# A change to a kernel

A Trainium2 kernel in raw Bass. Each change is traced through the code before it is run; then its result is given, and at the end why.

## The inputs

From the reference program:

~~~python
D_MODEL = 1024
BATCH = 1
SEQ = 1024
DEPTH = 1
DEC_BATCH = 8
DEC_SEQ = 4
PAST_LEN = 4096
PAGE_SIZE = 128
MIX_WIDTH = D_MODEL
N_ATT_HEADS = 4
ATT_HEAD_DIM = MIX_WIDTH // (4 * N_ATT_HEADS)
ATT_V_DIM = 2 * ATT_HEAD_DIM
ATT_WIDTH = N_ATT_HEADS * ATT_V_DIM
QK_WIDTH = N_ATT_HEADS * 2 * ATT_HEAD_DIM
CONV_WIDTH = MIX_WIDTH - ATT_WIDTH
CONV_K = 3
PROJ_WIDTH = 2 * QK_WIDTH + ATT_WIDTH + 3 * CONV_WIDTH
NUM_BUCKETS = 32
MAX_DISTANCE = 128
PEER_HEADS = 8
PEER_N_KEYS = 128
PEER_N_EXPERTS = PEER_N_KEYS * PEER_N_KEYS
PEER_TOPK = 16
PEER_KEY_DIM = 256
PEER_HALF = PEER_KEY_DIM // 2
PEER_BLOCK = 128
QUERY_BLOCK = 128
LN_EPS = 1e-5
DEEPNORM_ALPHA = (2.0 * DEPTH) ** 0.25
DEEPNORM_BETA = (8.0 * DEPTH) ** -0.25
kernel_name = "hybrid_diffattn_shortconv_peer_decode_step"
~~~

The reference program's inputs, by name, type and shape:

~~~text
x_prompt: float32 [1, 1024, 1024]
x_sample: float32 [8, 4, 1024]
cache_k: float32 [1, 320, 128, 4, 2, 64]
cache_v: float32 [1, 320, 128, 4, 128]
state_conv: float32 [1, 8, 2, 512]
page_table: int32 [8, 32]
c_prompt: float32 [1, 1024]
c_sample: float32 [8, 1024]
rel_bias: float32 [32, 4]
w_ada: float32 [1, 1024, 6144]
b_ada: float32 [1, 6144]
w_in: float32 [1, 1024, 3072]
lambda_q1: float32 [1, 64]
lambda_k1: float32 [1, 64]
lambda_q2: float32 [1, 64]
lambda_k2: float32 [1, 64]
subln_w: float32 [1, 128]
conv_w: float32 [1, 3, 512]
w_out: float32 [1, 1024, 1024]
ln1_g: float32 [1, 1024]
ln1_b: float32 [1, 1024]
w_pq: float32 [1, 1024, 2048]
sub_keys: float32 [1, 8, 2, 128, 128]
peer_u: float32 [1, 16384, 1024]
peer_v: float32 [1, 16384, 1024]
ln2_g: float32 [1, 1024]
ln2_b: float32 [1, 1024]
~~~

## The kernel

This version passes the check below. Parts that the changes do not touch are left out, as marked.

~~~python
import math
from contextlib import ExitStack
import numpy as np
import concourse.bass as bass
from concourse import mybir
F32 = mybir.dt.float32
U32 = mybir.dt.uint32
I32 = mybir.dt.int32
ALU = mybir.AluOpType
ACT = mybir.ActivationFunctionType
AX = mybir.AxisListType.X
ds = bass.ds
P = 128
D = 1024
KD = D // P
SEQ = 1024
TILES = SEQ // P
NB, NT = 8, 4
NS = NB * NT
NC = 1 + NB
H, DH, DV = 4, 64, 128
AW = H * DV
PAGES = 32
POOL = 320
PAST = PAGES * P
CONV = 3
BUCKETS, MAX_DIST = 32, 128
PH, PK, TOPK = 8, 128, 16
HP = 2 * PH
# ... lines 30 to 34 left out
BANK = 512
STRIP = SEQ + BANK
TOEP = STRIP + P - 1
TAIL = P + NT
# ... lines 39 to 41 left out
def take(eng, sem, n=1):
    eng.wait_ge(sem, n)
    eng.sem_inc(sem, -n)
class Steps:
    def __init__(self, eng, sem):
        self.eng, self.sem, self.n = eng, sem, 0
# ... lines 48 to 50 left out
    def done(self):
        self.eng.wait_ge(self.sem, self.n)
    def reset(self):
        if self.n:
            self.done()
            self.eng.sem_inc(self.sem, -self.n)
            self.n = 0
    def tell(self, *sems):
        self.done()
        for s in sems:
            self.eng.sem_inc(s, 1)
# ... lines 62 to 65 left out
def build(nc, A):
    with ExitStack() as top:
# ... lines 68 to 75 left out
        def sbuf(stack, name, shape, dt=F32):
            return stack.enter_context(nc.sbuf_tensor("sb_" + name, shape, dt))
        psum = top.enter_context(nc.psum_tensor("psum", [P, 8, BANK], F32))
# ... lines 79 to 82 left out
        ident = sbuf(top, "ident", [P, P])
        ones = sbuf(top, "ones", [P, P])
# ... lines 85 to 97 left out
                tensors |= dict(qT=sbuf(att, "qT", [P, H, SEQ + NS]), kT=sbuf(att, "kT", [P, H, SEQ + NS]),
                                v=sbuf(att, "v", [P, TILES + 1, AW]))
# ... lines 100 to 103 left out
                sample_attention(**tensors)
                end_stage()
            mix(**tensors)
            end_stage()
        peer(**tensors)
def condition(nc, A, sem, sbuf, psum, mod_dram, ident, sel, ones, modT, lam, eps, **_):
# ... lines 110 to 116 stand in the diff
        cT = sbuf(st, "cT", [P, KD, NC])
        lq = sbuf(st, "lq", [1, 4, DH])
        lw = sbuf(st, "lw", [1, 8])
        consts, w_land, w_free = sem("consts"), [sem(f"w_ada_land{u}") for u in range(SL)], [sem(f"w_ada_free{u}") for u in range(SL)]
        silu, cT_psum, cT_sbuf = sem("silu"), sem("cT_psum"), sem("cT_sbuf")
        m_psum, m_free = [sem(f"m_psum{u}") for u in range(2)], [sem(f"m_free{u}") for u in range(2)]
        mod_ready, modT_psum, lam_exp, lam_arg, lam_bc, lam_row = (sem("mod_ready"), sem("modT_psum"), sem("lam_exp"),
                                                                  sem("lam_arg"), sem("lam_bc"), sem("lam_row"))
        dve_c, act_c, ones_ready, mod_stored = sem("dve_c"), sem("act_c"), sem("ones_ready"), sem("mod_stored")
        w_v = A["w_ada"][0].rearrange("(k p) n -> p k n", p=P)
        with nc.Block() as block:
            @block.sync
            def _(sp):
                sp.dma_start(c[0:1, :], A["c_prompt"]).then_inc(consts, 16)
# ... lines 131 to 149 stand in the diff
                with act.Fori(0, NBLK // 6) as i:
                    for n in range(6):
                        take(act, m_psum[n % 2])
                        act.sem_inc(w_free[n % SL], 1)
                        nc.scalar.copy(mod[:, ds((i * 6 + n) * BANK, BANK)], psum[0:NC, n % 2, :]).then_inc(m_free[n % 2], 1)
                act.wait_ge(lam_arg, 1)
# ... lines 156 to 162 stand in the diff
                ins.then_inc(cT_psum, 1)
                pe.wait_ge(cT_sbuf, 1)
                pe.wait_ge(ones_ready, 1)
                for u in range(SL):
                    pe.sem_inc(w_free[u], 1)
                for u in range(2):
                    pe.sem_inc(m_free[u], 1)
# ... lines 170 to 180 stand in the diff
                pe.sem_inc(mod_ready, 1)
                for q, kind in enumerate((SHIFT1, SCALE1)):
                    for k in range(KD):
                        ins = nc.tensor.transpose(psum[:, 3, (q * KD + k) * NC:(q * KD + k + 1) * NC],
                                                  mod[:, kind * D + k * P:kind * D + (k + 1) * P], ident[0:NC, 0:NC])
                ins.then_inc(modT_psum, 1)
                pe.wait_ge(lam_row, 1)
                nc.tensor.matmul(psum[:, 4, 0:1], ones[0:1, :], lw[:, 4:5], start=True, stop=True).then_inc(lam_bc, 1)
            @block.vector
            def _(dve):
                step = Steps(dve, dve_c)
# ... lines 192 to 198 stand in the diff
                step.tell(lam_arg)
                dve.wait_ge(lam_exp, 1)
                step(nc.vector.tensor_tensor(lw[:, 5:6], lw[:, 2:3], lw[:, 3:4], ALU.subtract))
                step.done()
                step(nc.vector.tensor_scalar(lw[:, 4:5], lw[:, 5:6], LAM_INIT, None, ALU.add))
                step.tell(lam_row)
                dve.wait_ge(modT_psum, 1)
                for q in range(2):
                    step(nc.vector.tensor_scalar(modT[:, q], psum[:, 3, q * KD * NC:(q + 1) * KD * NC].rearrange(
                        "p (k c) -> p k c", k=KD), float(q % 2), None, ALU.add))
# ... lines 209 to 212 left out
def project(nc, A, sem, sbuf, psum, ident, modT, qT, kT, v, o_convT, **_):
    with ExitStack() as outer, ExitStack() as st:
# ... lines 215 to 221 left out
        S = {n: sem("pj_" + n) for n in names}
# ... lines 223 to 233 left out
        def tiles(eng, body):
# ... lines 235 to 237 left out
            body(0, None)
        with nc.Block() as block:
            @block.sync
            def _(sp):
                sp.dma_start(w[:, :, 0:2 * AW], w_v[:, :, 0:2 * AW]).then_inc(S["w_land"], 16)
                sp.dma_start(w[:, :, 2 * AW:3 * AW], w_v[:, :, 2 * AW:3 * AW]).then_inc(S["w_land"], 16)
                def body(u, t):
                    take(sp, D2["x_free"][u])
                    if t is None:
                        sp.dma_start(x[0:NS, u, :], xs).then_inc(D2["x_land"][u], 16)
# ... lines 248 to 256 stand in the diff
                    pe.sem_inc(D2["x_free"][u], 1)
                pe.wait_ge(S["w_land"], 32)
                def body(u, t):
                    n = NS if t is None else P
                    take(pe, D2["x_land"][u], 16)
                    take(pe, D2["xT_free"][0])
                    for k in range(KD):
                        ins = nc.tensor.transpose(psum[:, k // 4, (k % 4) * P:(k % 4) * P + n],
                                                  x[0:n, u, k * P:(k + 1) * P], ident[0:n, 0:n])
# ... lines 266 to 281 left out
            def _(act):
# ... lines 283 to 285 left out
                def body(u, t):
                    n = NS if t is None else P
                    at = SEQ if t is None else t * P
# ... lines 289 to 303 left out
                    else:
                        act.dma_start(flat(k_out[:, ds(t, 1), :]), qk[:, u, AW:2 * AW]).then_inc(D2["stored"][u], 16)
                        act.dma_start(flat(v_out[:, ds(t, 1), :]), vo[:, u, :]).then_inc(D2["stored"][u], 16)
# ... lines 307 to 319 left out
            def _(dve):
                step = Steps(dve, dve_c)
                dve.sem_inc(D2["xT_free"][0], 1)
                def body(u, t):
# ... lines 324 to 346 left out
def conv(nc, A, sem, sbuf, psum, hT, o_convT):
    with ExitStack() as st:
# ... lines 349 to 359 left out
        small, stored = sem("cv_small"), sem("cv_stored")
# ... lines 361 to 367 left out
        with nc.Block() as block:
            @block.sync
            def _(sp):
                with nc.allow_non_contiguous_dma("small"):
                    for j in range(CONV):
                        sp.dma_start(cw[:, :, j], A["conv_w"][0, j].rearrange("(c p) -> p c", p=P)).then_inc(small, 16)
                    for b in range(NB):
                        for r in range(2):
                            sp.dma_start(pre[:, :, b, r], A["state_conv"][0, b, r].rearrange("(c p) -> p c", p=P)).then_inc(small, 16)
                with sp.Fori(0, H) as c:
                    for j in range(3):
                        take(sp, free[j])
                        sp.dma_start(w[:, j], w_v[:, :, ds(c * P + COL[j], P)]).then_inc(land[j], 16)
# ... lines 381 to 387 left out
                sp.wait_ge(stored, 16 * 2 * (1 + NB))
            @block.tensor
            def _(pe):
                for j in range(3):
                    pe.sem_inc(free[j], 1)
                with pe.Fori(0, H) as c:
                    for part, (at, n) in enumerate(PARTS):
                        take(pe, psum_free)
                        for j in range(3):
                            if part == 0:
                                take(pe, land[j], 16)
                            for k in range(KD):
                                ins = nc.tensor.matmul(where(part, j), w[:, j, k, :], hT[:, k, at:at + n],
                                                       start=(k == 0), stop=(k == KD - 1))
                        ins.then_inc(psum_ready, 1)
            @block.scalar
            def _(act):
                with act.Fori(0, H) as c:
                    for part, (at, n) in enumerate(PARTS):
                        take(act, psum_ready)
                        if part == 2:
                            for j in range(3):
                                act.sem_inc(free[j], 1)
                        take(act, gc_free)
                        nc.scalar.copy(gc[:, at:at + n], where(part, 0)).then_inc(gc_ready, 1)
            @block.vector
            def _(dve):
# ... lines 415 to 417 left out
                dve.wait_ge(small, 16 * (CONV + 2 * NB))
                step(nc.vector.memset(z[:, 0:2], 0.0))
                step.reset()
                with dve.Fori(0, H) as c:
                    step(nc.vector.tensor_copy(cwc[:], flat(cw[:, ds(c, 1), :])))
                    step(nc.vector.tensor_copy(zs[:, :, 0:2], pre[:, ds(c, 1)].rearrange("p a b r -> p (a b) r")))
                    for part, (at, n) in enumerate(PARTS):
# ... lines 425 to 429 left out
                        else:
                            split = lambda ap: ap.rearrange("p (b t) -> p b t", t=NT)
# ... lines 432 to 450 left out
def prompt_attention(nc, A, sem, sbuf, psum, toep_dram, ident, ones, lam, qT, kT, v, o_att, **_):
    with ExitStack() as st:
        strip = sbuf(st, "strip", [P, H, STRIP])
        toeplitz(nc, A, sem, sbuf, psum, toep_dram, strip)
        q_now = sbuf(st, "q_now", [P, H, P])
        bias = sbuf(st, "bias_now", [P, H, SEQ])
# ... lines 457 to 459 left out
        mx, nmx = sbuf(st, "row_max", [P, 2, 2]), sbuf(st, "neg_max", [P, 2, 2])
        z, rz = sbuf(st, "row_sum", [P, 2, 2]), sbuf(st, "row_scale", [P, 2])
        names = ("staged_pe staged_dve stage_free s_ready s_free e_ready p_ready w_ready w_free wT_psum wT_free wT_ready "
                 "o_ready o_free").split()
        T = {n: sem("at_" + n) for n in names}
# ... lines 465 to 469 left out
        with nc.Block() as block:
            @block.gpsimd
            def _(pool):
                step = Steps(pool, pool_c)
                def body(t, nb):
                    take(pool, T["stage_free"])
                    step(nc.gpsimd.tensor_copy(q_now[:], qT[:, :, ds(t * P, P)]))
                    step(nc.gpsimd.tensor_copy(bias[:, :, 0:nb * BANK], strip[:, :, ds(SEQ - t * P, nb * BANK)]))
                    step.tell(T["staged_pe"], T["staged_dve"])
                    step.reset()
                tiles(pool, body)
            @block.tensor
            def _(pe):
                pe.sem_inc(T["s_free"], 1)
                pe.sem_inc(T["w_free"], 1)
                pe.sem_inc(T["wT_free"], 1)
                pe.sem_inc(T["o_free"], 1)
                def scores(h, nb):
# ... lines 488 to 492 left out
                    ins.then_inc(T["s_ready"], 1)
                def values(h, nb):
# ... lines 495 to 508 left out
                def body(t, nb):
                    take(pe, T["staged_pe"])
                    scores(0, nb)
                    for h in range(H):
                        if h + 1 < H:
                            scores(h + 1, nb)
                        values(h, nb)
                tiles(pe, body)
            @block.vector
            def _(dve):
# ... lines 519 to 545 left out
                def body(t, nb):
                    take(dve, T["staged_dve"])
                    biased(0, nb)
                    for h in range(H):
                        if h + 1 < H:
                            biased(h + 1, nb)
                        combined(h, nb)
                    step.reset()
                tiles(dve, body)
            @block.scalar
            def _(act):
                step = Steps(act, act_c)
                def exps(h, nb):
                    take(act, T["e_ready"])
                    u = h % 2
                    for m in range(2):
                        step(nc.scalar.activation(e[:, u, m, 0:nb * BANK], e[:, u, m, 0:nb * BANK], ACT.Exp,
                                                  bias=nmx[:, u, m:m + 1], accum_out=z[:, u, m:m + 1]))
# ... lines 564 to 569 left out
                def body(t, nb):
                    exps(0, nb)
                    for h in range(H):
                        if h + 1 < H:
                            exps(h + 1, nb)
                        turned(h, nb)
                    take(act, T["o_ready"])
                    step(nc.scalar.copy(flat(o_att[:, ds(t, 1), :]), psum[:, 6, :]))
                    step.tell(T["o_free"])
                    step.reset()
                tiles(act, body)
def toeplitz(nc, A, sem, sbuf, psum, toep_dram, strip):
    with ExitStack() as st:
# ... lines 583 to 586 left out
        land, out, back, wide, ps, pf, ev = (sem("tp_" + n) for n in "land out back wide psum free rows".split())
        dve_c = sem("tp_dve")
        cuts = [(a, min(BANK, TOEP - a)) for a in range(0, TOEP, BANK)]
        with nc.Block() as block:
            @block.sync
            def _(sp):
                sp.dma_start(rel[0:BUCKETS, :], A["rel_bias"]).then_inc(land, 16)
                sp.dma_start(hot[:], A["const_onehot"]).then_inc(land, 16)
                for h in range(H):
                    sp.wait_ge(ev, h + 1)
                    sp.dma_start(toep_dram[h], rows[:, h, :]).then_inc(out, 16)
                sp.wait_ge(out, 16 * H)
                for h in range(H):
                    f = toep_dram[h].rearrange("q m -> (q m)")[P - 1:P - 1 + P * (TOEP - 1)]
                    sp.dma_start(strip[:, h, :], f.rearrange("(q m) -> q m", q=P)[:, 0:STRIP]).then_inc(back, 16)
                sp.wait_ge(back, 16 * H)
            @block.tensor
            def _(pe):
                pe.wait_ge(wide, 1)
                pe.wait_ge(land, 32)
                for h in range(H):
                    if h >= 2:
                        pe.wait_ge(ev, h - 1)
                    for n, (a, w) in enumerate(cuts):
                        ins = nc.tensor.matmul(psum[:, 4 * (h % 2) + n, 0:w], relw[:, h, :], hot[:, a:a + w], start=True, stop=True)
                    ins.then_inc(ps, 1)
            @block.vector
            def _(dve):
                step = Steps(dve, dve_c)
                step(nc.vector.memset(rel[BUCKETS:BUCKETS + 1, :], MASKED))
                dve.wait_ge(land, 32)
                step.done()
                step(nc.vector.tensor_copy(relw[:], over(rel[:], P)))
                step.tell(wide)
            @block.scalar
            def _(act):
                for h in range(H):
                    act.wait_ge(ps, h + 1)
                    f = psum[:, 4 * (h % 2):4 * (h % 2) + 4, :].rearrange("p b n -> p (b n)")[:, 0:TOEP]
                    nc.scalar.copy(rows[:, h, :], f).then_inc(ev, 1)
def sample_attention(nc, A, sem, sbuf, psum, ident, lam, qT, kT, v, o_att, **_):
    R = H * 2 * NT
    CH = 4
    NCH = PAGES // CH
    WROW = 2 + AW + NB * R
    with ExitStack() as st:
        pt = sbuf(st, "page_table", [1, NB * PAGES], I32)
        kp = sbuf(st, "k_pages", [P, 2, CH, AW])
        vp = sbuf(st, "v_pages", [P, 2, CH, AW])
        kpT = sbuf(st, "k_pagesT", [P, 2, H, CH * P])
        q_all = sbuf(st, "q_rows", [P, NB, H, R])
        q_now = sbuf(st, "q_rows_now", [P, H, R])
        rel = sbuf(st, "rel_bias_s", [BUCKETS + 1, H])
        relr = sbuf(st, "rel_rows", [BUCKETS + 1, NT, H, 2, NT])
        hot = sbuf(st, "onehot_tail", [BUCKETS + 1, NT, TAIL + 1])
        rows = sbuf(st, "row_consts", [R, WROW])
        tail = sbuf(st, "tail_bias", [R, TAIL])
        far = sbuf(st, "far_bias", [R, 1])
        coef = sbuf(st, "map_coef", [R, 1])
        vb = sbuf(st, "v_new", [NT, NB, AW])
# ... lines 647 to 661 stand in the diff
                sp.dma_start(pt[:], A["page_table"].rearrange("(a b) n -> a (b n)", a=1)).then_inc(T["tab"], 16)
                sp.dma_start(rel[0:BUCKETS, :], A["rel_bias"]).then_inc(T["small"], 16)
                sp.dma_start(hot[:], A["const_tail"]).then_inc(T["small"], 16)
                sp.dma_start(rows[:], A["const_rows"]).then_inc(T["small"], 16)
# ... lines 666 to 683 stand in the diff
                    for u in range(2):
                        pe.sem_inc(T[f"{x}_free{u}"], 1)
# ... lines 686 to 691 stand in the diff
                                           start=(t == 0), stop=(t == NT - 1))
# ... lines 693 to 738 stand in the diff
            @block.scalar
# ... lines 740 to 768 stand in the diff
            @block.vector
            def _(dve):
                step = Steps(dve, dve_c)
                step(nc.vector.memset(rel[BUCKETS:BUCKETS + 1, :], MASKED))
                step(nc.vector.memset(relr[:], 0.0))
                step(nc.vector.memset(q_all[:], 0.0))
                step(nc.vector.memset(zero[:], 0.0))
                dve.wait_ge(T["small"], 16 * (3 + NB))
                step.done()
                for t in range(NT):
                    for m in range(2):
                        step(nc.vector.tensor_copy(relr[:, t, :, m, t], rel[:]))
                for h in range(H):
                    for m in range(2):
                        part = slice(m * DH, (m + 1) * DH)
                        r = h * 2 * NT + m * NT
                        step(nc.vector.tensor_copy(q_all[part, :, h, r:r + NT],
                                                   qT[part, h, SEQ:SEQ + NS].rearrange("p (b t) -> p b t", t=NT)))
                step.tell(T["q_ready"])
                dve.wait_ge(T["bias_psum"], 1)
                step(nc.vector.tensor_copy(far[:], psum[0:R, 0, TAIL:TAIL + 1]))
                step.done()
                step(nc.vector.tensor_scalar(tail[:], psum[0:R, 0, 0:TAIL], far[:], None, ALU.subtract))
                step(nc.vector.tensor_scalar(coef[:], rows[:, 1:2], lam[0:R, 1:2], rows[:, 0:1], ALU.mult, ALU.add))
# ... lines 793 to 828 stand in the diff
        ins = nc.tensor.matmul(psum[:, bank + n, :], lhsT, row_ap[:, n * BANK:(n + 1) * BANK], start=True, stop=True)
    return ins
def mix(nc, A, sem, sbuf, psum, x1_dram, h2_dram, mod_dram, gate2, ident, sel, ones, eps, o_att, o_convT, **_):
    with ExitStack() as st:
        w = sbuf(st, "w_out", [P, KD, D])
        mod = sbuf(st, "mod_rest", [NC, 4 * D])
        gate = sbuf(st, "gate1", [P, 2, D])
        sc2, sh2 = sbuf(st, "scale2", [P, 2, D]), sbuf(st, "shift2", [P, 2, D])
        lnr = sbuf(st, "ln1_rows", [1, 2, D])
# ... lines 838 to 850 left out
        T = {n: sem("mx_" + n) for n in
             ("w_land small rows_psum rows_free staged o_free x_land0 x_land1 x_free0 x_free1 ss_ready rt_ready on_ready "
              "oT_psum oT_ready mix_psum mix_free var_ready sd_ready rows_ready x1_ready0 x1_ready1 stored0 stored1").split()}
# ... lines 854 to 865 left out
        with nc.Block() as block:
            @block.sync
            def _(sp):
                sp.dma_start(lnr[:, 0, :], A["ln1_g"]).then_inc(T["small"], 16)
                sp.dma_start(lnr[:, 1, :], A["ln1_b"]).then_inc(T["small"], 16)
                sp.dma_start(subr[:], A["subln_w"]).then_inc(T["small"], 16)
                sp.dma_start(mod[:], mod_dram[:, GATE1 * D:]).then_inc(T["small"], 16)
                sp.dma_start(w[:], A["w_out"][0].rearrange("(k p) n -> p k n", p=P)).then_inc(T["w_land"], 16)
                def body(u, t):
                    take(sp, T[f"x_free{u}"])
                    if t is None:
                        sp.dma_start(x[0:NS, u, :], A["x_sample"].rearrange("b t d -> (b t) d")).then_inc(T[f"x_land{u}"], 16)
                    else:
                        sp.dma_start(x[:, u, :], flat(x_t[:, ds(t, 1), :])).then_inc(T[f"x_land{u}"], 16)
                tiles(sp, body)
            @block.gpsimd
            def _(pool):
                step = Steps(pool, pool_c)
                def body(u, t):
                    take(pool, T["o_free"])
                    if t is None:
                        step(nc.gpsimd.tensor_copy(o_now[0:NS, :], o_att[0:NS, TILES, :]))
                        step(nc.gpsimd.tensor_copy(c_now[:, :, 0:NS], o_convT[:, :, SEQ:SEQ + NS]))
                    else:
                        step(nc.gpsimd.tensor_copy(o_now[:], flat(o_att[:, ds(t, 1), :])))
                        step(nc.gpsimd.tensor_copy(c_now[:], o_convT[:, :, ds(t * P, P)]))
                    step.tell(T["staged"])
                    step.reset()
                tiles(pool, body)
            @block.tensor
            def _(pe):
                pe.sem_inc(T["o_free"], 1)
                pe.sem_inc(T["x_free0"], 1)
                pe.sem_inc(T["x_free1"], 1)
                pe.wait_ge(T["small"], 64)
# ... lines 901 to 905 left out
                nc.tensor.matmul(psum[:, 4, 0:DV], ones[0:1, :], subr[:], start=True, stop=True).then_inc(T["rows_psum"], 1)
                pe.wait_ge(T["w_land"], 16)
                def body(u, t):
                    n = NS if t is None else P
                    take(pe, T["on_ready"])
                    for h in range(H):
                        ins = nc.tensor.transpose(psum[:, 0, h * P:h * P + n], sq[0:n, h * P:(h + 1) * P], ident[0:n, 0:n])
                    ins.then_inc(T["oT_psum"], 1)
                    take(pe, T["mix_free"])
                    take(pe, T["oT_ready"])
                    for k in range(KD):
                        lhsT = oT[:, k, 0:n] if k < H else c_now[:, k - H, 0:n]
                        for c in range(2):
                            ins = nc.tensor.matmul(psum[0:n, 1 + c, :], lhsT, w[:, k, c * BANK:(c + 1) * BANK],
                                                   start=(k == 0), stop=(k == KD - 1))
                    ins.then_inc(T["mix_psum"], 1)
                tiles(pe, body)
            @block.scalar
            def _(act):
# ... lines 925 to 936 left out
                def body(u, t):
# ... lines 938 to 953 left out
                    else:
                        act.dma_start(flat(x1_t[:, ds(t, 1), :]), x1[:, u, :]).then_inc(T[f"stored{u}"], 16)
                        act.dma_start(flat(h2_t[:, ds(t, 1), :]), h2[:, u, :]).then_inc(T[f"stored{u}"], 16)
# ... lines 957 to 961 left out
            def _(dve):
# ... lines 963 to 967 left out
                def body(u, t):
# ... lines 969 to 984 left out
                    dve.sem_inc(T["o_free"], 1)
# ... lines 986 to 1013 left out
def peer(nc, A, sem, sbuf, psum, x1_dram, h2_dram, ident, ones, eps, gate2, **_):
# ... lines 1015 to 1017 left out
    with ExitStack() as st:
# ... lines 1019 to 1027 left out
        sc = sbuf(st, "scores_pk", [P, HP, PK])
        qT = sbuf(st, "queriesT", [P, HP, P])
# ... lines 1030 to 1042 left out
        T = {n: sem("pr_" + n) for n in
             ("w_land consts rows_psum rows_free rows_ready sub_psum sub_free setup_pe "
              "hsel_land hsel_free_pe hsel_free_act hsel_now hT_psum hT_ready qp_psum qp_ready qT_psum qT_ready sc_psum sc_ready sc_free "
              "e_ready staged hcur_ready hcur_free dots_ready dots_free diag_ready diag_free f_psum f_free f_ready "
              "gx_ready gx_done g_ready var_ready sd_ready y_ready y_stored xres_land xres_free w_free").split()}
# ... lines 1048 to 1054 left out
        def run(eng, expert, select, finish=lambda t, c: None, tidy=lambda: None):
# ... lines 1056 to 1077 left out
        with nc.Block() as block:
            @block.sync
            def _(sp):
                sp.dma_start(w[:], A["w_pq"][0].rearrange("(k p) n -> p k n", p=P)).then_inc(T["w_land"], 16)
                sp.dma_start(qT[:], A["sub_keys"][0].rearrange("h q n d -> n (h q) d")).then_inc(T["consts"], 16)
                sp.dma_start(f[0:1, :], A["ln2_g"]).then_inc(T["consts"], 16)
                sp.dma_start(h_cur[0:1, :], A["ln2_b"]).then_inc(T["consts"], 16)
                sp.dma_start(fold[:], A["const_fold"]).then_inc(T["consts"], 16)
                sp.dma_start(iota[:], A["const_iota"]).then_inc(T["consts"], 16)
                def select(t, c):
                    if c == 0:
                        take(sp, T["hsel_free_pe"])
                        take(sp, T["hsel_free_act"])
                        sp.dma_start(h_sel[:], flat(h2_t[:, ds(index(t), 1), :])).then_inc(T["hsel_land"], 16)
                def store(t):
# ... lines 1093 to 1095 left out
                    else:
                        sp.dma_start(flat(y_t[:, ds(t, 1), :]), f[:]).then_inc(T["y_stored"], 16)
# ... lines 1098 to 1134 left out
            def _(pe):
# ... lines 1136 to 1148 left out
                def expert(t, c):
# ... lines 1150 to 1154 left out
                    for s in range(GROUP):
                        take(pe, T["diag_ready"])
                        slot = (c * GROUP + s) % RING
                        for n in range(2):
                            ins = nc.tensor.matmul(psum[:, n, :], diag[:, c % 2, s, :], ring[:, slot, D + n * BANK:D + (n + 1) * BANK],
                                                   start=(c == 0 and s == 0), stop=(c == last and s == GROUP - 1),
                                                   skip_group_check=True)
# ... lines 1162 to 1390 left out
def shape_constants():
# ... lines 1392 to 1400 left out
    tail = hot(P + np.arange(NT)[:, None] - np.arange(TAIL)[None, :])
    far = hot(np.full((NT, 1), PAST))
    R = H * 2 * NT
    r = np.arange(R)
    head, second, token = r // (2 * NT), (r // NT) % 2, r % NT
    mask = (head[:, None] == np.arange(AW)[None, :] // DV)
    comb = token[:, None, None] + NT * np.arange(NB)[None, :, None] == np.arange(NS)[None, None, :]
# ... lines 1408 to 1430 left out
    A = {}
    for name, a in arrays.items():
        A[name] = nc.dram_tensor(f"in_{name}", a.shape, _mybir.dt.from_np(a.dtype), kind="ExternalInput").ap()
    for name, shape in _OUTS.items():
        A[name] = nc.dram_tensor(f"out_{name}", shape, _mybir.dt.float32, kind="ExternalOutput").ap()
# ... lines 1436 to 1438 left out
~~~

## The check

Each version is built for the chip and then run in the instruction-level simulator with its race detector on. The run must end, and the outputs must be finite and agree with the reference within bounds. A version can fail by a data race, a semaphore race, a deadlock, NaN or inf, wrong values, a read of memory that it has not written, or a refusal by the build. The simulator fills memory that was never written with NaN and refuses most reads of bytes that still belong to an earlier tile. The race detector takes semaphore waits and drains, with what follows from them, as order. Queue order serves between TensorE's matmuls and transposes, except in the row-tile case below; on another engine it does not order a compute instruction's write after an earlier compute instruction's read, whatever the distance. It also counts as data races, when nothing orders them, two engines on one PSUM bank and 32-partition quadrant, reads included; two matmuls from different row tiles of one tiling mode into one bank and quadrant; and two Pool instructions in which different Q7 cores both read or both write the same 16 partitions, the cores being counted from each operand's start partition. A wait on an engine's compute instruction covers its earlier compute instructions. Most reads of SBUF or PSUM bytes last written under another tensor's name are refused, padding included.

## Change 1, to the kernel above

~~~diff
--- before.py
+++ after.py
@@ -110,7 +110,7 @@
     NBLK, SL = 12, 3
     with ExitStack() as st:
         w = sbuf(st, "w_ada", [P, SL, KD, BANK])
-        b = sbuf(st, "b_ada", [1, 6 * D])
+        b = sbuf(st, "b_ada", [1, SL, BANK])
         mod = sbuf(st, "mod", [NC, 6 * D])
         c = sbuf(st, "c", [NC, D])
         cs = sbuf(st, "c_silu", [NC, D])
@@ -131,19 +131,19 @@
                 sp.dma_start(c[1:NC, :], A["c_sample"]).then_inc(consts, 16)
                 sp.dma_start(ident[:], A["const_ident"]).then_inc(consts, 16)
                 sp.dma_start(sel[:], A["const_sel"]).then_inc(consts, 16)
-                sp.dma_start(b[:], A["b_ada"]).then_inc(consts, 16)
                 for n, name in enumerate(("lambda_q1", "lambda_k1", "lambda_q2", "lambda_k2")):
                     sp.dma_start(lq[:, n, :], A[name]).then_inc(consts, 16)
                 with sp.Fori(0, NBLK // SL) as i:
                     for u in range(SL):
                         take(sp, w_free[u])
                         sp.dma_start(w[:, u], w_v[:, :, ds((i * SL + u) * BANK, BANK)]).then_inc(w_land[u], 16)
+                        sp.dma_start(b[:, u, :], A["b_ada"][:, ds((i * SL + u) * BANK, BANK)]).then_inc(w_land[u], 16)
                 sp.wait_ge(mod_ready, 1)
                 sp.dma_start(mod_dram, mod[:]).then_inc(mod_stored, 16)
                 sp.wait_ge(mod_stored, 16)
             @block.scalar
             def _(act):
-                act.wait_ge(consts, 9 * 16)
+                act.wait_ge(consts, 8 * 16)
                 nc.scalar.activation(cs[:], c[:], ACT.Silu).then_inc(silu, 1)
                 act.wait_ge(cT_psum, 1)
                 nc.scalar.copy(cT[:], psum[:, 2, 0:KD * NC].rearrange("p (k c) -> p k c", k=KD)).then_inc(cT_sbuf, 1)
@@ -156,7 +156,7 @@
                 nc.scalar.activation(lw[:, 2:4], lw[:, 0:2], ACT.Exp).then_inc(lam_exp, 1)
             @block.tensor
             def _(pe):
-                pe.wait_ge(consts, 9 * 16)
+                pe.wait_ge(consts, 8 * 16)
                 pe.wait_ge(silu, 1)
                 for k in range(KD):
                     ins = nc.tensor.transpose(psum[:, 2, k * NC:(k + 1) * NC], cs[:, k * P:(k + 1) * P], ident[0:NC, 0:NC])
@@ -170,11 +170,11 @@
                 with pe.Fori(0, NBLK // 6) as i:
                     for n in range(6):
                         u, m = n % SL, n % 2
-                        take(pe, w_land[u], 16)
+                        take(pe, w_land[u], 32)
                         take(pe, m_free[m])
                         for k in range(KD):
                             nc.tensor.matmul(psum[0:NC, m, :], cT[:, k, :], w[:, u, k, :], start=(k == 0), stop=False)
-                        nc.tensor.matmul(psum[0:NC, m, :], ones[0:1, 0:NC], b[:, ds((i * 6 + n) * BANK, BANK)],
+                        nc.tensor.matmul(psum[0:NC, m, :], ones[0:1, 0:NC], b[:, u, :],
                                          start=False, stop=True).then_inc(m_psum[m], 1)
                 for m in range(2):
                     take(pe, m_free[m])
@@ -192,7 +192,7 @@
                 step(nc.vector.memset(ones[:], 1.0))
                 step(nc.vector.memset(eps[:], EPS))
                 step.tell(ones_ready)
-                dve.wait_ge(consts, 9 * 16)
+                dve.wait_ge(consts, 8 * 16)
                 for n in range(2):
                     step(nc.vector.tensor_tensor_reduce(lq[:, 2 * n, :], lq[:, 2 * n, :], lq[:, 2 * n + 1, :], 1.0, 0.0,
                                                         ALU.mult, ALU.add, lw[:, n:n + 1]))
@@ -248,9 +248,6 @@
                     else:
                         sp.dma_start(x[:, u, :], flat(x_t[:, ds(t, 1), :])).then_inc(D2["x_land"][u], 16)
                 tiles(sp, body)
-            @block.gpsimd
-            def _(pool):
-                pass
             @block.tensor
             def _(pe):
                 for u in range(2):
@@ -647,15 +644,25 @@
         vb_now = sbuf(st, "v_new_now", [NT, AW])
         sc = sbuf(st, "scores_s", [R, PAST + NT])
         pT = sbuf(st, "probsT", [P, PAGES + 1, R])
-        mx, nmx, z, rz = (sbuf(st, n, [R, 1]) for n in ("mx_s", "nmx_s", "z_s", "rz_s"))
+        mx, nmx, rz = (sbuf(st, n, [R, 1]) for n in ("mx_s", "nmx_s", "rz_s"))
+        mxs, z = sbuf(st, "mx_chunks", [R, NCH]), sbuf(st, "z_parts", [R, NCH // 2])
+        ex = qT[0:R].rearrange("r h n -> r (h n)")
         comb = sbuf(st, "comb_now", [R, NS])
         om = sbuf(st, "o_masked", [R, AW])
         zero = sbuf(st, "zeros_s", [R, NS + AW])
         T = {n: sem("sa_" + n) for n in
-             ("small q_ready bias_psum setup k_free0 k_free1 k_land0 k_land1 v_free0 v_free1 v_land0 v_land1 "
-              "kT_done_act kT_done_dve kT_free_act kT_free_dve kT_act kT_dve s_ready s_free new_k new_free probs pT_psum pT_ready o_psum "
-              "o_free om_ready om_free sum_ready tab scores_done max_ready z_ready").split()}
+             ("tab small q_ready bias_psum setup k_free0 k_free1 k_land0 k_land1 v_free0 v_free1 v_land0 v_land1 "
+              "kT_act kT_dve kT_done_act kT_done_dve kT_free_act kT_free_dve s_ready s_free s_copied q_now max_ready "
+              "exp_ready z_ready pT_psum pT_ready pT_free o_psum om_ready om_free sum_ready").split()}
         dve_c, act_c = sem("sa_dve"), sem("sa_act")
+        EXPS, VSLOT = NCH // 2, 3
+        def exp_cols(p):
+            return slice(p * 2 * BANK, (p + 1) * 2 * BANK + (NT if p == EXPS - 1 else 0))
+        def samples(eng, body):
+            body(0, None)
+            with eng.Fori(0, NB - 1) as i:
+                body(i + 1, i)
+            body(None, NB - 1)
         with nc.Block() as block:
             @block.sync
             def _(sp):
@@ -666,18 +673,23 @@
                 for b in range(NB):
                     sp.dma_start(vb[:, b, :], v[b * NT:(b + 1) * NT, TILES, :]).then_inc(T["small"], 16)
                 sp.wait_ge(T["tab"], 16)
-                caches = [(A["cache_k"][0].rearrange("g p h m d -> g p (h m d)"), kp, "k"),
-                          (A["cache_v"][0].rearrange("g p h d -> g p (h d)"), vp, "v")]
-                with sp.Fori(0, NB) as b:
-                    for cache, slots, x in caches:
-                        with sp.Fori(0, NCH // 2) as c:
-                            for u in range(2):
-                                take(sp, T[f"{x}_free{u}"])
-                                for g in range(CH):
-                                    page = sp.value_load(pt[0:1, ds(b * PAGES + c * (2 * CH) + (u * CH + g), 1)],
-                                                         min_val=0, max_val=POOL - 1)
-                                    sp.dma_start(slots[:, u, g, :], cache[ds(page, 1)].rearrange("a p n -> (a p) n"))\
-                                        .then_inc(T[f"{x}_land{u}"], 16)
+                cache_k = A["cache_k"][0].rearrange("g p h m d -> g p (h m d)")
+                cache_v = A["cache_v"][0].rearrange("g p h d -> g p (h d)")
+                def load(cache, slots, x, b, c):
+                    u = c % 2
+                    take(sp, T[f"{x}_free{u}"])
+                    with sp.Fori(0, CH) as g:
+                        page = sp.value_load(pt[0:1, ds(g + (b * PAGES + c * CH), 1)], min_val=0, max_val=POOL - 1)
+                        sp.dma_start(slots[:, u, ds(g, 1), :].rearrange("p a n -> p (a n)"),
+                                     cache[ds(page, 1)].rearrange("a p n -> (a p) n")).then_inc(T[f"{x}_land{u}"], 16)
+                def body(b, prev):
+                    for c in range(NCH):
+                        if b is not None:
+                            load(cache_k, kp, "k", b, c)
+                        if prev is not None and c >= NCH // 2:
+                            for j in range(2):
+                                load(cache_v, vp, "v", prev, 2 * (c - NCH // 2) + j)
+                samples(sp, body)
             @block.tensor
             def _(pe):
                 for x in "kv":
@@ -686,6 +698,8 @@
                 pe.sem_inc(T["kT_free_act"], 2)
                 pe.sem_inc(T["kT_free_dve"], 2)
                 pe.sem_inc(T["s_free"], 1)
+                pe.sem_inc(T["pT_free"], 2)
+                pe.sem_inc(T["om_free"], 1)
                 pe.wait_ge(T["q_ready"], 1)
                 for t in range(NT):
                     ins = nc.tensor.matmul(psum[0:R, 0, 0:TAIL + 1], relr[:, t].rearrange("p h m t -> p (h m t)"), hot[:, t, :],
@@ -693,46 +707,73 @@
                 ins.then_inc(T["bias_psum"], 1)
                 pe.wait_ge(T["setup"], 1)
                 nc.tensor.matmul(psum[0:NS, 6, :], zero[:, 0:NS], zero[:, NS:], start=True, stop=False, skip_group_check=True)
-                with pe.Fori(0, NB) as b:
-                    take(pe, T["new_k"])
-                    with pe.Fori(0, NCH // 2) as c:
-                        for u in range(2):
-                            take(pe, T[f"k_land{u}"], 16 * CH)
-                            for h in range(H):
-                                who = "act" if h % 2 else "dve"
-                                take(pe, T[f"kT_free_{who}"])
-                                for g in range(CH):
-                                    ins = nc.tensor.transpose(psum[:, h, g * P:(g + 1) * P], kp[:, u, g, h * P:(h + 1) * P], ident[:])
-                                ins.then_inc(T[f"kT_{who}"], 1)
+                def turn_keys(c):
+                    u = c % 2
+                    take(pe, T[f"k_land{u}"], 16 * CH)
+                    for h in range(H):
+                        who = "act" if h % 2 else "dve"
+                        take(pe, T[f"kT_free_{who}"])
+                        for g in range(CH):
+                            ins = nc.tensor.transpose(psum[:, h, g * P:(g + 1) * P], kp[:, u, g, h * P:(h + 1) * P], ident[:])
+                        ins.then_inc(T[f"kT_{who}"], 1)
+                def score(c):
+                    for h in range(H):
+                        take(pe, T["kT_done_act" if h % 2 else "kT_done_dve"])
+                        if h == 0:
                             take(pe, T["s_free"])
-                            for h in range(H):
-                                take(pe, T["kT_done_act" if h % 2 else "kT_done_dve"])
-                                ins = nc.tensor.matmul(psum[0:R, 4, :], q_now[:, h, :], kpT[:, u, h, :],
-                                                       start=(h == 0), stop=(h == H - 1))
-                            ins.then_inc(T["s_ready"], 1)
+                        ins = nc.tensor.matmul(psum[0:R, 4, :], q_now[:, h, :], kpT[:, c % 2, h, :],
+                                               start=(h == 0), stop=(h == H - 1))
+                    ins.then_inc(T["s_ready"], 1)
+                def score_new(b):
                     take(pe, T["s_free"])
                     for h in range(H):
                         ins = nc.tensor.matmul(psum[0:R, 4, 0:NT], q_now[:, h, :], kT[:, h, ds(b * NT + SEQ, NT)],
                                                start=(h == 0), stop=(h == H - 1))
                     ins.then_inc(T["s_ready"], 1)
-                    take(pe, T["probs"])
-                    for g in range(PAGES + 1):
-                        n = P if g < PAGES else NT
-                        ins = nc.tensor.transpose(psum[0:n, g // 16, (g % 16) * R:(g % 16 + 1) * R], sc[:, g * P:g * P + n],
-                                                  ident[0:R, 0:R])
+                def turn_probs(g):
+                    if g < EXPS:
+                        take(pe, T["exp_ready"])
+                    take(pe, T["pT_free"])
+                    for j in range(8 if g < EXPS else 1):
+                        at = (g * 8 + j) * P
+                        n = P if g < EXPS else NT
+                        col = (g % 2) * 8 * R + j * R
+                        ins = nc.tensor.transpose(psum[0:n, 5, col:col + R], ex[:, at:at + n], ident[0:R, 0:R])
                     ins.then_inc(T["pT_psum"], 1)
-                    take(pe, T["pT_ready"])
+                def values(c):
+                    take(pe, T[f"v_land{c % 2}"], 16 * CH)
+                    if c % 2 == 0:
+                        take(pe, T["pT_ready"])
+                    for g in range(CH):
+                        ins = nc.tensor.matmul(psum[0:R, 7, :], pT[:, c * CH + g, :], vp[:, c % 2, g, :],
+                                               start=(c == 0 and g == 0), stop=False)
+                    ins.then_inc(T[f"v_free{c % 2}"], 1)
+                def body(b, prev):
+                    if b is not None:
+                        take(pe, T["q_now"])
+                        turn_keys(0)
                     for c in range(NCH):
-                        take(pe, T[f"v_land{c % 2}"], 16 * CH)
-                        for g in range(CH):
-                            ins = nc.tensor.matmul(psum[0:R, 7, :], pT[:, c * CH + g, :], vp[:, c % 2, g, :],
-                                                   start=(c == 0 and g == 0), stop=False)
-                        ins.then_inc(T[f"v_free{c % 2}"], 1)
-                    nc.tensor.matmul(psum[0:R, 7, :], pT[0:NT, PAGES, :], vb_now[:],
-                                     start=False, stop=True).then_inc(T["o_psum"], 1)
-                    take(pe, T["om_ready"])
-                    nc.tensor.matmul(psum[0:NS, 6, :], comb[:], om[:], start=False, stop=False,
-                                     skip_group_check=True).then_inc(T["om_free"], 1)
+                        if b is not None:
+                            if c + 1 < NCH:
+                                turn_keys(c + 1)
+                            score(c)
+                        if prev is not None:
+                            if 1 <= c <= EXPS + 1:
+                                turn_probs(c - 1)
+                            if VSLOT <= c < VSLOT + NCH // 2:
+                                values(2 * (c - VSLOT))
+                                values(2 * (c - VSLOT) + 1)
+                            if c == VSLOT + NCH // 2 - 1:
+                                take(pe, T["pT_ready"])
+                                nc.tensor.matmul(psum[0:R, 7, :], pT[0:NT, PAGES, :], vb_now[:],
+                                                 start=False, stop=True).then_inc(T["o_psum"], 1)
+                    if b is not None:
+                        score_new(b)
+                    if prev is not None:
+                        take(pe, T["om_ready"])
+                        nc.tensor.matmul(psum[0:NS, 6, :], comb[:], om[:], start=False, stop=False,
+                                         skip_group_check=True).then_inc(T["om_free"], 1)
+                samples(pe, body)
                 for u in range(2):
                     take(pe, T[f"v_free{u}"])
                     take(pe, T[f"k_free{u}"])
@@ -740,29 +781,35 @@
             def _(act):
                 step = Steps(act, act_c)
                 act.wait_ge(T["setup"], 1)
-                with act.Fori(0, NB) as b:
-                    with act.Fori(0, NCH // 2) as c:
-                        for u in range(2):
-                            for h in (1, 3):
-                                take(act, T["kT_act"])
-                                step(nc.scalar.copy(kpT[:, u, h, :], psum[:, h, :]))
-                                step.tell(T["kT_done_act"], T["kT_free_act"])
+                def copy_keys(c):
+                    for h in (1, 3):
+                        take(act, T["kT_act"])
+                        if h == 3:
+                            act.sem_inc(T[f"k_free{c % 2}"], 1)
+                        step(nc.scalar.copy(kpT[:, c % 2, h, :], psum[:, h, :]))
+                        step.tell(T["kT_done_act"], T["kT_free_act"])
+                def body(b, prev):
+                    if b is not None:
+                        copy_keys(0)
+                    for c in range(NCH):
+                        if b is not None and c + 1 < NCH:
+                            copy_keys(c + 1)
+                        if prev is not None and c < EXPS:
+                            if c == 0:
+                                take(act, T["max_ready"])
+                            s = exp_cols(c)
+                            step(nc.scalar.activation(ex[:, s], sc[:, s], ACT.Exp, bias=nmx[:], accum_out=z[:, c:c + 1]))
+                            step.tell(*([T["exp_ready"]] + ([T["z_ready"]] if c == EXPS - 1 else [])))
+                        if b is not None:
                             take(act, T["s_ready"])
-                            act.sem_inc(T[f"k_free{u}"], 1)
-                            step(nc.scalar.activation(sc[:, ds((c * 2 + u) * BANK, BANK)], psum[0:R, 4, :], ACT.Identity, bias=far[:]))
-                            step.tell(T["s_free"])
-                        step.reset()
-                    take(act, T["s_ready"])
-                    step(nc.scalar.activation(sc[:, PAST:PAST + NT], psum[0:R, 4, 0:NT], ACT.Identity, bias=far[:]))
-                    step.tell(T["s_free"], T["scores_done"])
-                    take(act, T["max_ready"])
-                    step(nc.scalar.activation(sc[:], sc[:], ACT.Exp, bias=nmx[:], accum_out=z[:]))
-                    step.tell(T["probs"], T["z_ready"])
-                    take(act, T["pT_psum"])
-                    step(nc.scalar.copy(pT[:, 0:PAGES, :].rearrange("p (b g) r -> p b (g r)", b=2), psum[:, 0:2, :]))
-                    step(nc.scalar.copy(pT[0:NT, PAGES, :], psum[0:NT, 2, 0:R]))
-                    step.tell(T["pT_ready"])
+                            step(nc.scalar.activation(sc[:, c * BANK:(c + 1) * BANK], psum[0:R, 4, :], ACT.Identity, bias=far[:]))
+                            step.tell(T["s_free"], T["s_copied"])
+                    if b is not None:
+                        take(act, T["s_ready"])
+                        step(nc.scalar.activation(sc[:, PAST:PAST + NT], psum[0:R, 4, 0:NT], ACT.Identity, bias=far[:]))
+                        step.tell(T["s_free"], T["s_copied"])
                     step.reset()
+                samples(act, body)
                 act.wait_ge(T["sum_ready"], 1)
                 nc.scalar.copy(o_att[0:NS, TILES, :], psum[0:NS, 6, :]).then_inc(act_c, 1)
                 act.wait_ge(act_c, 1)
@@ -793,36 +840,62 @@
                 step.tell(T["setup"], T["setup"])
                 step.reset()
                 mask, combs = rows[:, 2:2 + AW], rows[:, 2 + AW:].rearrange("p (b n) -> p b n", b=NB)
-                with dve.Fori(0, NB) as b:
-                    step(nc.vector.tensor_copy(q_now[:], q_all[:, ds(b, 1)].rearrange("p a h r -> p (a h) r")))
-                    step(nc.vector.tensor_copy(vb_now[:], vb[:, ds(b, 1), :].rearrange("p a n -> p (a n)")))
-                    step.tell(T["new_k"])
+                def copy_keys(c):
+                    for h in (0, 2):
+                        take(dve, T["kT_dve"])
+                        step(nc.vector.tensor_copy(kpT[:, c % 2, h, :], psum[:, h, :]))
+                        step.tell(T["kT_done_dve"], T["kT_free_dve"])
+                def body(b, prev):
+                    if b is not None:
+                        step(nc.vector.tensor_copy(q_now[:], q_all[:, ds(b, 1)].rearrange("p a h r -> p (a h) r")))
+                        step.tell(T["q_now"])
+                        copy_keys(0)
+                    if prev is not None:
+                        step(nc.vector.tensor_copy(vb_now[:], vb[:, ds(prev, 1), :].rearrange("p a n -> p (a n)")))
+                    for c in range(NCH):
+                        if b is not None and c + 1 < NCH:
+                            copy_keys(c + 1)
+                        if b is not None:
+                            take(dve, T["s_copied"])
+                            if c < NCH - 1:
+                                step(nc.vector.tensor_reduce(mxs[:, c:c + 1], sc[:, c * BANK:(c + 1) * BANK], AX, ALU.max))
+                        if prev is not None and 1 <= c <= EXPS + 1:
+                            take(dve, T["pT_psum"])
+                            g = c - 1
+                            if g < EXPS:
+                                step(nc.vector.tensor_copy(pT[:, g * 8:(g + 1) * 8, :].rearrange("p g r -> p (g r)"),
+                                                           psum[:, 5, (g % 2) * 8 * R:(g % 2 + 1) * 8 * R]))
+                            else:
+                                step(nc.vector.tensor_copy(pT[0:NT, PAGES, :], psum[0:NT, 5, 0:R]))
+                            step.tell(T["pT_ready"], T["pT_free"])
+                        if prev is not None and c == EXPS + 1:
+                            take(dve, T["z_ready"])
+                            step(nc.vector.tensor_reduce(rz[:], z[:], AX, ALU.add))
+                            step.done()
+                            step(nc.vector.reciprocal(rz[:], rz[:]))
+                            step.done()
+                            step(nc.vector.tensor_tensor(rz[:], rz[:], coef[:], ALU.mult))
+                            step.done()
+                            take(dve, T["om_free"])
+                            step(nc.vector.tensor_scalar(comb[:], combs[:, ds(prev, 1), :].rearrange("p a n -> p (a n)"),
+                                                         rz[:], None, ALU.mult))
+                    if prev is not None:
+                        take(dve, T["o_psum"])
+                        step(nc.vector.tensor_tensor(om[:], psum[0:R, 7, :], mask, ALU.mult))
+                        step.tell(T["om_ready"])
+                    if b is not None:
+                        take(dve, T["s_copied"])
+                        step(nc.vector.tensor_tensor(sc[:, PAST - P:], sc[:, PAST - P:], tail[:], ALU.add))
+                        step.done()
+                        step(nc.vector.tensor_reduce(mxs[:, NCH - 1:NCH], sc[:, (NCH - 1) * BANK:], AX, ALU.max))
+                        step.done()
+                        step(nc.vector.tensor_reduce(mx[:], mxs[:], AX, ALU.max))
+                        step.done()
+                        step(nc.vector.tensor_scalar(nmx[:], mx[:], -1.0, None, ALU.mult))
+                        step.tell(T["max_ready"])
                     step.reset()
-                    with dve.Fori(0, NCH // 2) as c:
-                        for u in range(2):
-                            for h in (0, 2):
-                                take(dve, T["kT_dve"])
-                                step(nc.vector.tensor_copy(kpT[:, u, h, :], psum[:, h, :]))
-                                step.tell(T["kT_done_dve"], T["kT_free_dve"])
-                        step.reset()
-                    take(dve, T["scores_done"])
-                    step(nc.vector.tensor_tensor(sc[:, PAST - P:], sc[:, PAST - P:], tail[:], ALU.add))
-                    step.done()
-                    step(nc.vector.tensor_reduce(mx[:], sc[:], AX, ALU.max))
-                    step.done()
-                    step(nc.vector.tensor_scalar(nmx[:], mx[:], -1.0, None, ALU.mult))
-                    step.tell(T["max_ready"])
-                    take(dve, T["z_ready"])
-                    step(nc.vector.reciprocal(rz[:], z[:]))
-                    step.done()
-                    step(nc.vector.tensor_tensor(rz[:], rz[:], coef[:], ALU.mult))
-                    step.done()
-                    step(nc.vector.tensor_scalar(comb[:], combs[:, ds(b, 1), :].rearrange("p a n -> p (a n)"), rz[:], None, ALU.mult))
-                    take(dve, T["o_psum"])
-                    step(nc.vector.tensor_tensor(om[:], psum[0:R, 7, :], mask, ALU.mult))
-                    step.tell(T["om_ready"])
-                    take(dve, T["om_free"])
-                    step.reset()
+                samples(dve, body)
+                take(dve, T["om_free"])
                 dve.sem_inc(T["sum_ready"], 1)
 def bcast_rows(nc, psum, bank, lhsT, row_ap):
     for n in range(2):
~~~

### Trace

1. The diff, in order.
- `condition`: `b` becomes `[1, SL, BANK]`. A second DMA joins each `w_land[u]` round, with `take(pe, w_land[u], 32)`. The `consts` waits drop from 9·16 to 8·16.
- `project`: an empty `gpsimd` body is removed.
- `sample_attention` tensors: `ex` is a view of `qT[0:R]`. `mxs` is `[32, 8]`, `z` is `[32, 4]`, and the semaphore list is new. `samples` pipelines sample b against prev.
- SP: K and V loads are interleaved, with an inner `Fori` over pages.
- PE: keys use banks 0-3, scores bank 4, turned probabilities bank 5 (two 256-column halves), the sum bank 6, values bank 7.
- ACT: exponentials come in four pieces from `sc` to `ex`.
- DVE: maxima per chunk, copies from bank 5 to `pT`, row scale, `om`.

2. `consts`: does the count still match? The DMAs left are `c` twice, `ident`, `sel` and four lambdas, which is 8, or 128. It matches `8 * 16`.

3. `b` slots: can slot u be overwritten while it is read? SP takes `w_free[u]`, then issues w and b, each worth 16. PE waits for 32, so both DMAs have fully landed whatever their order. ACT increments `w_free[n % SL]` only after `m_psum`, which sits on the bias matmul, the last reader of slot u. Rounds are 4·3 = 12 = 2·6. The last round leaves no fill pending. Closed.

4. The removed `gpsimd` body only passed. It carried no waits.

5. `ex` over `qT`: size and liveness. `qT` has 4·1056 = 4224 columns and `ex` needs 4100. `qT` is read by the `q_all` copies, which finish before `step.tell(T["q_ready"])`. ACT's first exponential comes after `take(act, T["max_ready"])`, which DVE tells later still. `score_new` reads `kT`, not `qT`. Sample attention is followed by `end_stage()` and then `mix`, whose signature has no named `qT`. ACT writes columns 0..4099 under the `qT` name before any transpose, because `exp_ready` gates it. The last piece is `exp_cols(3)` = 3072..4099, so the four new columns for g=4 are covered.

6. `sc` reuse: can ACT overwrite scores not yet exponentiated? At c, ACT runs exp(c) over chunks 2c and 2c+1, waits for it in `tell`, then writes chunk c. Chunk 0 goes after exp(0), chunk 1 after exp(0), chunk 3 after exp(3). For c ≥ 4 every exponential is done. DVE's earlier reads of `sc` precede its `max_ready`. Closed.

7. Deadlock between SP and PE: V chunk 0 loads at SP c=4, behind K chunk 4, which needs chunk 2 freed. ACT frees chunk 2 after PE's `turn_keys(2)` at PE c=1. PE wants V chunk 0 at c=3, after `turn_keys(4)`. V chunk 2 needs `v_free0` from `values(0)` at c=3, and K chunk 5 needs chunk 3, turned at c=2. In the last body no keys exist and V flows alone. At the end of a body PE issues `score_new` before `take(pe, T["om_ready"])`, and DVE gives `om_ready` before the last `s_copied`. No cycle appears.

8. `kpT`, `q_now`, `vb_now`: is slot (c+1)%2 still read by score(c-1)? ACT has taken that chunk's `s_ready`, and DVE its `s_copied`. `q_now` is rewritten after the last `s_copied`, which follows `score_new`. `vb_now` is rewritten after the previous `o_psum`. All ordered.

9. `comb`, `om`, `z`, `nmx`: DVE takes `om_free` (initially 1) before writing `comb` and `om`. One increment per sample remains matched, with the final take outside the loop. `z_ready` comes before DVE's later `nmx` write. DVE's read of `z` is done before the next `max_ready`. Closed.

10. Bank 5: PE does `take(pe, T["pT_free"])` and writes `psum[0:n, 5, col:col + R]` with `col = (g % 2) * 8 * R + j * R`. DVE takes `pT_psum`, reads `psum[:, 5, (g % 2) * 8 * R:...]`, then tells `pT_ready` and `pT_free`. PE starts with `pe.sem_inc(T["pT_free"], 2)`. For g=0 the value goes 2→1; for g=1 it goes 1→0. Both go without any increment from DVE. The halves are columns 0..255 and 256..511, so the bytes are disjoint, but 512 fp32 are exactly one bank. The Trainium skill's PSUM page says that TensorE writing while VectorE reads one bank and quadrant collides even at disjoint columns.

11. Does some other wait order DVE's copy of g=0 before PE's `turn_probs(1)`? In `body(i + 1, i)`, DVE at c=1 runs `copy_keys(2)`, takes `s_copied`, reduces, and then copies g=0. PE at c=2 runs `turn_keys(3)`, `score(2)`, `turn_probs(1)`. `turn_keys(3)` consumes `kT_free_dve` from `copy_keys(2)`, and `score(2)` consumes `kT_done_dve` from `copy_keys(2)`. Both are told before DVE's copy of g=0. `s_free` and `exp_ready` come from ACT, which at that point has waited on nothing DVE signals after the copy. So nothing puts that copy before the PE writes.

12. The last body, `body(None, NB - 1)`, is plainer. PE runs `turn_probs(0)` at c=1 and `turn_probs(1)` at c=2, gated only by `exp_ready` and the two initial credits. `values(0)`, with its `pT_ready`, comes first at c=3, after `turn_probs(2)`. DVE may read g=0 from bank 5, partitions 0-127, while PE writes g=1 to all 128 partitions. The same pair recurs later: `turn_probs(2)` needs only the credit from copy 0, so it is unordered with copy 1 in this body.

13. Other banks: banks 0-3 have one head each. The key credits return in head order, so head h of the next chunk follows the copy of head h. Bank 4 has a single credit. DVE reads bank 7 before `om_ready`, which PE takes before the next `values`. Bank 6 is read only after `sum_ready`. Only bank 5 is left open.

14. Weighing: the remaining changes close. The bank 5 double buffer with two credits lets TensorE write one half of a bank while VectorE reads the other, and no semaphore chain orders the two. The gap is in the code's ordering, so it holds on every schedule, and is first met in `body(i + 1, i)` at g=0 against g=1. The forecast is a data race of the PSUM bank kind.

Verdict before the run: it fails with a data race (chance of passing: 5 in 100).

### Result

The version failed with a data race.

~~~text
PsumBankConflict: PSUM bank conflict (core 0): PE WRITE(psum) and the earlier DVE READ(psum) both use PSUM bank 5, partitions 0-31, and nothing orders them: the earlier instruction is DVE instruction #530 and engine PE is only synchronized with DVE instructions through #528.
Prior Instruction I-4671 : DVE TensorCopy out=[dt.float32@sb_probsT_set:[[1056, 128], [1, 256]]] in=[dt.float32@psum_set+2560:[[4096, 128], [1, 256]]]  update:S[sa_dve]++1
Current Instruction I-3640 :  PE Matmult out=[dt.float32@psum_set+2816:[[4096, 128], [1, 32]]] in=[dt.float32@sb_ident_set:[[128, 32], [1, 32]], dt.float32@sb_qT_set+1024:[[4224, 32], [1, 128]]] start_tensor_calc=True stop_tensor_calc=True is_transpose=True tile_size=(32, 128) tile_position=(0, 0) 
~~~

## Trying a fix

Steps 10 and 11 found this. The prior read at psum+2560 is DVE's g=0 copy, #530; the PE write at psum+2816, from qT+1024, opens `turn_probs(1)`. PE knows DVE only through #528. Bank 5 is one resource, so `pT_free` needs one initial credit; no bank is spare.

~~~diff
--- before.py
+++ after.py
@@ -699,5 +699,5 @@
                 pe.sem_inc(T["kT_free_dve"], 2)
                 pe.sem_inc(T["s_free"], 1)
-                pe.sem_inc(T["pT_free"], 2)
+                pe.sem_inc(T["pT_free"], 1)
                 pe.sem_inc(T["om_free"], 1)
                 pe.wait_ge(T["q_ready"], 1)
~~~

With one credit, each `turn_probs` waits for DVE's completed copy of the previous group, across samples too. The new risk is a deadlock. DVE's copy at c needs only `turn_keys(c + 1)`, `score(c)` and `turn_probs(c - 1)`, which PE issues by its own c; the next `turn_probs` comes at c+1. Takes and increments stay five per sample. A pass is likely, unless this report hid another fault. Chance of passing: 91 in 100.

The patched version passed the check.

The run confirms that one starting credit orders each of PE's writes to bank 5 after DVE's copy before it, and that no deadlock follows; the patched version was not run on a chip. It cures the fault. It gives up turning one group while DVE copies the previous one; the two column halves stay, without serving as two buffers. The forecast's "needs only" is too narrow: where `b` is not `None`, `take(dve, T["s_copied"])` also makes DVE's copy wait for ACT's score copy, which for `c < EXPS` comes behind ACT's exponential.

## Why change 1 failed

The rule that decides is stated in the check and in the Trainium skill's PSUM page: TensorE and VectorE need an order between them per bank and 32-partition quadrant, whatever the columns. Before the change, all groups were turned into banks 0-2 under one `pT_psum`, and PE took `pT_ready`, told after ACT's copies, before it wrote those banks again. On a chip, overlapping accesses raise `PSUM_COLLISION` and can return wrong data, so the result can be wrong; whether the two overlap in a given run was not tried.

The trace in hindsight. The forecast was right, and steps 10 to 12 decided it. Step 9 is sound: `om_free` gets nine increments (one at the start, eight from samples) against nine takes, and wherever a later `nmx` write exists, DVE has taken `z_ready` before it. Step 5 has a false sentence: ACT does not write all of columns 0..4099 before any transpose, since `exp_ready` is told once per piece and PE may turn piece 0 before piece 1 is written. Its conclusion holds because each turn reads only columns already written. On later users of `qT`, `mix(**tensors)` passes it, but `mix` takes it only through `**_`; its body is partly unprinted. The patched version keeps `ex`, `sc`, the `kpT` order and the loads unchanged, which settles the doubts of steps 5 to 9 for the simulator only.

To carry over. When a PSUM double buffer gets two starting credits, check whether both slots lie in one bank and quadrant; if they do, disjoint columns do not help, and any two engines that use the slots, here TensorE writing and VectorE reading, need an order between them.
